# A change to a kernel

A Trainium2 kernel in Tile. Each change is traced through the code before it is run; then its result is given, and at the end why.

## The reference

~~~python
import numpy as np
def setup_inputs():
    batch, m, k, n = 16, 512, 512, 512
    return {
        "a": np.random.randn(batch, k, m).astype(np.float32),
        "b": np.random.randn(batch, n, k).astype(np.float32),
    }
def reference(a: np.ndarray, b: np.ndarray) -> np.ndarray:
    return np.matmul(a.transpose(0, 2, 1), b.transpose(0, 2, 1)).astype(np.float32)
import numpy as _np_drawn
_drawn = setup_inputs
def setup_inputs():
    _np_drawn.random.seed(27415084)
    return _drawn()
~~~

## The kernel

This version passes the check below.

~~~python
from contextlib import ExitStack
import concourse.bass as bass
import concourse.tile as tile
from concourse import bass_utils, mybir
from concourse.masks import make_identity
from concourse._compat import with_exitstack
@with_exitstack
def kernel_body(
    ctx: ExitStack,
    tc: tile.TileContext,
    a: bass.AP,
    b: bass.AP,
    out: bass.AP,
):
    nc = tc.nc
    P = 128
    B, K, M = a.shape
    _, N, _ = b.shape
    KO = K // P
    KJ = KO // 2
    MO = M // P
    NR = 2 * N // P
    assert B % 2 == 0 and B > 8
    f32 = mybir.dt.float32
    cdt = mybir.dt.bfloat16
    a_v = a.rearrange("b (ki ko) m -> b ki ko m", ko=KO)
    b_v = b.rearrange("(p g) (ni r) k -> p (g ni) r k", g=2, r=NR)
    out_v = out.rearrange("b (mi mo) n -> b mi mo n", mo=MO)
    LOADS = 4
    PAIRS = 3
    OUTS = 5
    LAG = 3
    TAIL = 3
    H = B // 2
    STORED = H - (H - OUTS) + 1
    stored = tc.alloc_semaphore("stored")
    all_stored = nc.sync.alloc_register("all_stored")
    with tc.tile_critical():
        sb = lambda name, shape, dt: ctx.enter_context(nc.sbuf_tensor(name, shape, dt))
        ps = lambda name, shape, dt: ctx.enter_context(nc.psum_tensor(name, shape, dt))
        sem = tc.alloc_semaphore
        a_sb = [sb(f"a_sb{s}", [P, KO, M], f32) for s in range(LOADS)]
        b_sb = [sb(f"b_sb{s}", [P, NR, K], f32) for s in range(PAIRS)]
        o_sb = [sb(f"o_sb{s}", [P, 2, MO, N], f32) for s in range(OUTS)]
        a_bf = [sb(f"a_bf{s}", [P, KO, M], cdt) for s in range(2)]
        b_bf = sb("b_bf", [P, NR, K], cdt)
        bt_sb = [sb(f"bt_sb{s}", [P, KJ, N], f32) for s in range(2)]
        identity = sb("identity", [P, P], f32)
        bt_ps = ps("bt_ps", [P, KJ, NR, P], f32)
        o_ps = [ps(f"o_ps{s}", [P, MO // 2, N], f32) for s in range(2)]
        a_in = [sem(f"a_in{s}") for s in range(LOADS)]
        b_in = [sem(f"b_in{s}") for s in range(PAIRS)]
        o_out = [sem(f"o_out{s}") for s in range(OUTS)]
        turned = sem("turned")
        summed = sem("summed")
        last_go = sem("last_go")
        half_go = sem("half_go")
        id_go = sem("id_go")
        bc_go = sem("bc_go")
        bt_go = sem("bt_go")
        ac_go = sem("ac_go")
        od_go = sem("od_go")
        oa_go = sem("oa_go")
        def store(eng, j, part=slice(0, 2)):
            eng.dma_start(
                out_v[2 * j + part.start:2 * j + part.stop].rearrange("b p mo n -> p b mo n"),
                o_sb[j % OUTS][:, part],
            ).then_inc(o_out[j % OUTS] if j + OUTS < H else stored, 16)
        def run_sp(sp):
            for i in range(B):
                for p in ([0] if i == 0 else [(i + 1) // 2] if i % 2 and i + 1 < B else []):
                    if p >= PAIRS:
                        sp.wait_ge(turned, p - PAIRS + 1)
                    sp.dma_start(b_sb[p % PAIRS][:], b_v[p]).then_inc(b_in[p % PAIRS], 16)
                s, use = i % LOADS, i // LOADS
                if use:
                    sp.wait_ge(summed, MO * (i - LOADS) + 1)
                if i % 2 == 0 and i // 2 >= OUTS:
                    sp.wait_ge(o_out[i // 2 % OUTS], 16 * (i // 2 // OUTS))
                sp.dma_start(a_sb[s][:], a_v[i]).then_inc(a_in[s], 16)
            for j in range(H - TAIL, H - 1):
                sp.wait_ge(summed, MO * (2 * j + 2) + 3)
                store(sp, j)
            sp.wait_ge(summed, MO * (B - 1) + 1)
            sp.wait_ge(half_go, 1)
            store(sp, H - 1, slice(0, 1))
            sp.wait_ge(last_go, 3)
            store(sp, H - 1, slice(1, 2))
            sp.reg_mov(all_stored, 16 * STORED)
        def run_pool(pool):
            pool.sem_inc(od_go, 1)
            pool.sem_inc(oa_go, 1)
            pool.memset(identity[:], 0.0).then_inc(id_go, 1)
            pool.wait_ge(id_go, 1)
            pool.affine_select(
                out=identity[:],
                in_=identity[:],
                compare_op=mybir.AluOpType.not_equal,
                fill=1.0,
                base=0,
                pattern=[[-1, P]],
                channel_multiplier=1,
            ).then_inc(id_go, 1)
        def cast_a(act, i):
            s = i % LOADS
            act.wait_ge(a_in[s], 16 * (i // LOADS + 1))
            act.copy(a_bf[i % 2][:], a_sb[s][:]).then_inc(ac_go, 1)
        def copy_out(eng, i, rm, go):
            q = rm if isinstance(rm, int) else rm.stop - 1
            eng.wait_ge(summed, MO * i + q + 1)
            copy = eng.copy if eng is nc.scalar else eng.tensor_copy
            h = q // 2
            p = rm - 2 * h if isinstance(rm, int) else slice(None)
            copy(o_sb[i // 2 % OUTS][:, i % 2, rm, :], o_ps[h][:, p, :]).then_inc(go, 1)
        def run_dve(dve):
            def cast_b(p, h):
                n = 3 if h and p + 1 == H else 1
                r = slice(h * NR // 2, (h + 1) * NR // 2)
                dve.wait_ge(b_in[p % PAIRS], 16 * (p // PAIRS + 1))
                dve.tensor_copy(b_bf[:, r, :], b_sb[p % PAIRS][:, r, :]).then_inc(bc_go, n)
            def turn(p, g):
                if g == 0:
                    dve.wait_ge(turned, p + 1)
                dve.tensor_copy(
                    bt_sb[g][:].rearrange("p j (ni r) -> p j ni r", r=NR),
                    bt_ps[:].rearrange("p j r (g ni) -> p g j ni r", g=2)[:, g],
                ).then_inc(bt_go, 1)
            cast_b(0, 0)
            cast_b(0, 1)
            turn(0, 0)
            for p in range(H):
                if p + 1 < H:
                    cast_b(p + 1, 0)
                copy_out(dve, 2 * p, slice(0, 2), od_go)
                turn(p, 1)
                if p + 1 < H:
                    cast_b(p + 1, 1)
                    copy_out(dve, 2 * p + 1, slice(0, 2), od_go)
                    turn(p + 1, 0)
            copy_out(dve, B - 1, slice(0, 2), last_go)
        def run_act(act):
            cast_a(act, 0)
            for i in range(B - 1):
                cast_a(act, i + 1)
                copy_out(act, i, slice(2, 4), oa_go)
                j, odd = divmod(i - LAG, 2)
                if odd and 0 <= j < H - TAIL:
                    store(act, j)
            act.drain().then_inc(half_go, 1)
            copy_out(act, B - 1, 2, last_go)
            copy_out(act, B - 1, 3, last_go)
        def run_pe(pe):
            def take(s, n=1):
                pe.wait_ge(s, n).then_inc(s, -n)
            def turn(h):
                take(bc_go)
                w = b_bf[:].bitcast(f32).rearrange("p r (pk j) -> p r j pk", j=KJ)
                for j in range(KJ):
                    for r in range(h * NR // 2, (h + 1) * NR // 2):
                        last = pe.transpose(bt_ps[:, j, r, :], w[:, r, j, :], identity[:])
                if h:
                    last.then_inc(turned, 1)
            def half(x, h):
                a_r = a_bf[x][:].rearrange("p rk (pm rm) -> p rk rm pm", rm=MO)
                bt_h = bt_sb[x][:].bitcast(cdt).rearrange("p j (n h) -> p j h n", h=2)
                if h == 0:
                    if x == 0:
                        take(bt_go)
                    take(ac_go)
                take((od_go, oa_go)[h])
                for q in range(2):
                    for rk in range(KO):
                        last = pe.matmul(
                            o_ps[h][:, q, :],
                            a_r[:, rk, 2 * h + q, :],
                            bt_h[:, rk // 2, rk % 2, :],
                            start=(rk == 0),
                            stop=(rk == KO - 1),
                        )
                    last.then_inc(summed, 1)
            pe.wait_ge(id_go, 2)
            turn(0)
            turn(1)
            with pe.Fori(0, H) as _i:
                half(0, 0)
                half(0, 1)
                take(bt_go)
                turn(0)
                half(1, 0)
                turn(1)
                half(1, 1)
        run_sp(nc.sync)
        run_pool(nc.gpsimd)
        run_dve(nc.vector)
        run_act(nc.scalar)
        run_pe(nc.tensor)
    nc.sync.wait_ge(stored, nc.sync.snap(all_stored))
_INS = ['a', 'b']
_OUTS = [((16, 512, 512), 'float32')]
def kernel(**inputs):
    import numpy as _np
    import concourse.bacc as _bacc
    import concourse.tile as _tile
    from concourse import mybir as _mybir
    from concourse.bass_utils import run_bass_kernel_spmd as _run
    nc = _bacc.Bacc("TRN2", target_bir_lowering=False, num_devices=1)
    arrays, args = {}, []
    for name in _INS:
        a = _np.ascontiguousarray(inputs[name])
        if a.dtype.kind in "iu":
            a = a.astype(_np.int64)
        arrays[f"in_{name}_dram"] = a
        args.append(nc.dram_tensor(f"in_{name}_dram", a.shape, _mybir.dt.from_np(a.dtype), kind="ExternalInput").ap())
    for i, (shape, dtype) in enumerate(_OUTS):
        dt = _mybir.dt.from_np(_np.dtype(dtype))
        args.append(nc.dram_tensor(f"out_{i}_dram", shape, dt, kind="ExternalOutput").ap())
    with _tile.TileContext(nc) as tc:
        kernel_body(tc, *args)
    r = _run(nc, [arrays], core_ids=[0])
    got = tuple(r.results[0][f"out_{i}_dram"] for i in range(len(_OUTS)))
    return got[0]
~~~

## The check

Each version is built for the chip and then run in the instruction-level simulator with its race detector on. The run must end, and the outputs must be finite and agree with the reference within bounds. A version can fail by a data race, a semaphore race, a deadlock, NaN or inf, wrong values, a read of memory that it has not written, or a refusal by the build. The simulator fills memory that was never written with NaN and refuses most reads of bytes that still belong to an earlier tile. Tile gives a tile its slot at its first write; tiles of one tag take their slots in the order in which the code first writes them, while other ready work may be reordered; a deadlock over slots is found when the kernel is built.

## Change 1, to the kernel above

~~~diff
--- before.py
+++ after.py
@@ -71,7 +71,10 @@
                 for p in ([0] if i == 0 else [(i + 1) // 2] if i % 2 and i + 1 < B else []):
                     if p >= PAIRS:
                         sp.wait_ge(turned, p - PAIRS + 1)
-                    sp.dma_start(b_sb[p % PAIRS][:], b_v[p]).then_inc(b_in[p % PAIRS], 16)
+                    for r in (slice(0, NR // 2), slice(NR // 2, NR)) if p == 0 else (slice(0, NR),):
+                        sp.dma_start(
+                            b_sb[p % PAIRS][:, r, :], b_v[p][:, r, :]
+                        ).then_inc(b_in[p % PAIRS], 16)
                 s, use = i % LOADS, i // LOADS
                 if use:
                     sp.wait_ge(summed, MO * (i - LOADS) + 1)
@@ -116,7 +119,7 @@
             def cast_b(p, h):
                 n = 3 if h and p + 1 == H else 1
                 r = slice(h * NR // 2, (h + 1) * NR // 2)
-                dve.wait_ge(b_in[p % PAIRS], 16 * (p // PAIRS + 1))
+                dve.wait_ge(b_in[p % PAIRS], 16 * (p // PAIRS + 1 + (p % PAIRS == 0)))
                 dve.tensor_copy(b_bf[:, r, :], b_sb[p % PAIRS][:, r, :]).then_inc(bc_go, n)
             def turn(p, g):
                 if g == 0:
~~~

### Trace

1. Hunk 1, in `run_sp`: the single load of `b_sb[p % PAIRS][:]` becomes a loop over row slices `r`. For `p == 0` there are two loads, rows 0:4 and 4:8; for other `p`, one load of rows 0:8. Each adds 16 to `b_in[p % PAIRS]`. Hunk 2, in `cast_b`: the wait on `b_in[p % PAIRS]` gains 16 when `p % PAIRS == 0`. No buffer, PSUM bank or other semaphore is altered.

2. Shapes. B = 16, K = N = M = 512, NR = 2*512/128 = 8, KO = 4, KJ = 2, H = 8. `b_v` is [8, 128, 8, 512], so `b_v[0][:, 0:4, :]` is [128, 4, 512], and the destination `b_sb[0][:, 0:4, :]` has the same shape. Dim 0 steps one partition row on the SBUF side, and each run of 4*512 fp32 is 8 KiB inside that row. The second slice covers rows 4:8, with no overlap and no gap. For `p > 0`, `slice(0, NR)` names the whole tile, as the old form did. Source and destination are fp32 and the queue is SP, so no cast during the DMA is asked for.

3. Python form. `for r in (..., ...) if p == 0 else (slice(0, NR),):` iterates over a conditional expression, whose else branch is a one-element tuple. `r` does not collide with another name in `run_sp`; `s`, `use` and `i` remain separate. It parses.

4. Counts on slot 0, by hand. Pairs 0, 3 and 6 use it. Loads leave `b_in[0]` at 32 after pair 0, 48 after pair 3 and 64 after pair 6. Waits are 16*(0+1+1) = 32, 16*(1+1+1) = 48 and 16*(2+1+1) = 64. Slot 1 holds pairs 1, 4, 7: loads give 16, 32, 48, and waits are 16, 32, 48. Slot 2 holds pairs 2, 5: loads give 16, 32, and waits are 16, 32. Every wait equals the total increments through its own pair.

5. Can the wait for 32 be met while one half of pair 0 is still landing? Two DMAs share one semaphore here, and the Trainium skill's DMA page warns that another transfer's partial engine completions can fill a count early. The two pair 0 loads contribute at most 16 each, so 32 needs both complete unless a third load adds to the semaphore. That third load is pair 3, issued at i = 5 after `sp.wait_ge(turned, p - PAIRS + 1)`, that is turned >= 1. `last.then_inc(turned, 1)` comes only after PE has taken `bc_go` for both halves, and both casts of pair 0 sit behind the wait for 32. No third increment can stand in.

6. Does any wait want the intermediate 16 on `b_in[0]`? Both `cast_b(0, 0)` and `cast_b(0, 1)` ask for 32, so the first cast does not start after half the data. The order in which the two loads finish is irrelevant, and no wait distinguishes them.

7. Refill of slot 0 at later trips. Pair 3 overwrites `b_sb[0]` after turned >= 1, when both DVE casts reading it have signalled through `bc_go`. Pair 6 at i = 11 waits turned >= 4, which follows pair 3's casts. For that load the count rises from 48 to 64 after the 48 waits have passed. The slot is free each time.

8. Could the extra load block progress? It is issued at i = 0 with no wait ahead of it, then `a_sb[0]` is loaded, then i = 1 issues pair 1. The SP wait at i = 5 needs turned >= 1, which depends only on pair 0 and the identity (`id_go` 2). Casts of pair 0 need 32, and both contributions are already issued, so the start is not circular.

9. Neighbours on SP: the additional DMA touches only `b_sb[0]` rows 4:8, which nothing else reads or writes before pair 0's cast. `all_stored` stays 16*6 = 96: stores j = 3 to 6 give four and j = 7 gives two. That accounting is untouched, and space is unchanged.

10. The riskiest new access is the cast of rows 0:4 or 4:8 of pair 0 while two loads share `b_in[0]`. The line `dve.wait_ge(b_in[p % PAIRS], 16 * (p // PAIRS + 1 + (p % PAIRS == 0)))` closes it at 32, with the pair 3 load held by `turned`. No fault was found; the forecast is a pass.

Verdict before the run: it passes the check (chance of passing: 96 in 100).

### Result

The version passed the check. It also gave the right result on a Trainium2 chip.

## Why change 1 passed

A near version failed with a semaphore race:

~~~text
SemaphoreRace: DVE (I-120) waits for semaphore $105 b_in0 >= 16, which can be met by SP (I-57) (incremented it to 16) and also by SP (I-58) (incremented it to 32): on hardware the wait may pass after either.
~~~

From that version to this one:

~~~diff
--- before.py
+++ after.py
@@ -120,5 +120,5 @@
                 n = 3 if h and p + 1 == H else 1
                 r = slice(h * NR // 2, (h + 1) * NR // 2)
-                dve.wait_ge(b_in[p % PAIRS], 16 * (p // PAIRS + 1 + (p % PAIRS == 0 and (p > 0 or h))))
+                dve.wait_ge(b_in[p % PAIRS], 16 * (p // PAIRS + 1 + (p % PAIRS == 0)))
                 dve.tensor_copy(b_bf[:, r, :], b_sb[p % PAIRS][:, r, :]).then_inc(bc_go, n)
             def turn(p, g):
~~~

The place most likely to break is the first cast of pair 0. Change 1 makes two loads of pair 0 each add 16 to `b_in[0]`, and their order of completion is not fixed. A wait for 16 would therefore not name one load.

The kept line, `dve.wait_ge(b_in[p % PAIRS], 16 * (p // PAIRS + 1 + (p % PAIRS == 0)))`, gives 32 for both halves of pair 0. That takes both loads in full, because the only other increment that could come, pair 3's, is held by `sp.wait_ge(turned, p - PAIRS + 1)`, which needs `turned` 1, after both casts. Later pairs in slot 0 wait for 48 and 64, the totals with the extra 16 included.

The near version had `(p > 0 or h)` in that term, so `cast_b(0, 0)` waited for 16 * (0 + 1 + 0) = 16. Its message says exactly that: `b_in0 >= 16` can be met by SP I-57 (to 16) and also by I-58 (to 32). I-57 and I-58 are likely the two half loads.

The deciding rule comes from the message and agrees with the Trainium skill's DMA page: two DMAs in flight that share a semaphore can fill each other's count, and only the full total shows that the data landed. The near version's effect on a chip is not run.

The trace in hindsight. The forecast was right. Step 5 decided it: with at most 16 from each half load, 32 needs both, and pair 3 cannot add before the casts. Step 6 names the contrast that the near version failed on, a wait for the intermediate 16. Recounted: slot 0 totals 32, 48, 64 against waits 32, 48, 64; slot 1 16, 32, 48; slot 2 16, 32; pair 6 at i = 11 waits for `turned` 4; `STORED` is 6, so 96, with six stores on `stored`. No step rested on left-out lines. The result settles that the build accepts the half-tile loads and that the checker sees no race on them.

To carry over. When one load is split into several DMAs that add to the same semaphore with no order between them, check that every wait on it asks for the total of all of them, and that any later load that adds to it is ordered after the wait or after the loads that the wait counts. A wait for the first part alone does not name a part.
